# A change to a kernel

A Trainium2 kernel in Tile. Each change is traced through the code before it is run; then its result is given, and at the end why.

## The inputs

From the reference program:

~~~python
D_MODEL = 1024
BATCH = 1
SEQ = 256
DEPTH = 2
N_BRANCH = 4
W_BRANCH = 256
NORM_EPS = 1e-6
S5_GROUP = 16
S5_GROUPS = W_BRANCH // S5_GROUP
S5_STATE = 64
ATT_HEADS = 4
ATT_DIM = W_BRANCH // ATT_HEADS
IDX_HEADS = 4
IDX_DIM = 32
TOPK_MAX = 256
Q_BLOCK = 128
ROPE_THETA = 10000.0
RG_BLOCKS = 4
RG_BDIM = W_BRANCH // RG_BLOCKS
RG_C = 8.0
CONV_WIDTH = 4
RW_HEADS = 4
RW_DIM = W_BRANCH // RW_HEADS
RW_DECAY_LORA = 32
RW_A_LORA = 32
RW_GATE_LORA = 64
RW_GN_EPS = 64e-5
RW_WIDTHS = (W_BRANCH, W_BRANCH, W_BRANCH, RW_DECAY_LORA, RW_A_LORA, RW_GATE_LORA)
RW_COLS = 3 * W_BRANCH + RW_DECAY_LORA + RW_A_LORA + RW_GATE_LORA
IN_WIDTHS = (W_BRANCH,
             W_BRANCH, W_BRANCH, W_BRANCH,
             IDX_HEADS * IDX_DIM, IDX_DIM, IDX_HEADS,
             W_BRANCH, W_BRANCH,
             RW_COLS)
D_IN = 6 * W_BRANCH + IDX_HEADS * IDX_DIM + IDX_DIM + IDX_HEADS + RW_COLS
N_EXPERTS = 16
N_GROUPS = 4
EXP_PER_GROUP = N_EXPERTS // N_GROUPS
TOP_K = 2
~~~

The reference program's inputs, by name, type and shape:

~~~text
x: float32 [1, 256, 1024]
c: float32 [1, 1024]
positions: int32 [1, 256]
ada_w: float32 [2, 1024, 6144]
ada_b: float32 [2, 6144]
mix_norm_g: float32 [2, 1024]
w_in: float32 [2, 1024, 2596]
gate_w: float32 [2, 1024, 4096]
gate_b: float32 [2, 4096]
branch_w: float32 [2, 4, 256, 1024]
out_w: float32 [2, 1024, 1024]
s5_lam_re: float32 [2, 16, 64]
s5_lam_im: float32 [2, 16, 64]
s5_log_step: float32 [2, 16]
s5_b_re: float32 [2, 16, 64, 16]
s5_b_im: float32 [2, 16, 64, 16]
s5_c_re: float32 [2, 16, 16, 64]
s5_c_im: float32 [2, 16, 16, 64]
s5_d: float32 [2, 256]
s5_glu_w: float32 [2, 256, 256]
s5_glu_b: float32 [2, 256]
rg_conv_w: float32 [2, 4, 256]
rg_conv_b: float32 [2, 256]
rg_wr: float32 [2, 4, 64, 64]
rg_br: float32 [2, 4, 64]
rg_wi: float32 [2, 4, 64, 64]
rg_bi: float32 [2, 4, 64]
rg_lam: float32 [2, 256]
rw_mu: float32 [2, 896]
rw_w0: float32 [2, 256]
rw_w_up: float32 [2, 32, 256]
rw_a0: float32 [2, 256]
rw_a_up: float32 [2, 32, 256]
rw_g_up: float32 [2, 64, 256]
rw_k_k: float32 [2, 256]
rw_k_a: float32 [2, 256]
rw_r_k: float32 [2, 4, 64]
rw_gn_w: float32 [2, 256]
rw_gn_b: float32 [2, 256]
ffn_norm_g: float32 [2, 1024]
router_w: float32 [1024, 16]
router_b: float32 [16]
exp_w1: float32 [2, 16, 1024, 512]
exp_w3: float32 [2, 16, 1024, 512]
exp_w2: float32 [2, 16, 512, 1024]
final_norm_g: float32 [1024]
~~~

## The kernel

This version passes the check below. Parts that the changes do not touch are left out, as marked.

~~~python
import math
from contextlib import ExitStack
import numpy as np
import concourse.bass as bass
import concourse.tile as tile
from concourse import mybir
from concourse.bass import ds
F32 = mybir.dt.float32
BF16 = mybir.dt.bfloat16
I32 = mybir.dt.int32
F32R = mybir.dt.float32r
AF = mybir.ActivationFunctionType
OP = mybir.AluOpType
AX = mybir.AxisListType
ET = mybir.EngineType
P = 128
L, D, T = 2, 1024, 256
W = 256
KT = D // P
NE, NPAIR, DE = 16, 8, 512
# ... lines 21 to 23 left out
KEEP = 1
# ... lines 25 to 27 left out
PSB = dict(acc=3, mx=2, rw=3)
# ... lines 29 to 53 left out
def flat(ap):
    n = len(ap.shape)
    if n == 2:
        return ap
    names = " ".join("abcd"[: n - 1])
    return ap.rearrange(f"p {names} -> p ({names})")
def bc(ap, shape):
    return ap.to_broadcast(list(shape))
class Pages:
    def __init__(self, pool, name, n):
        self.tiles = [pool.tile([P, 2048], F32, tag=f"{name}{i}", name=f"{name}{i}") for i in range(n)]
        self.free_pages = list(range(n))
        self.slots = []
        self.used = {}
        self.owner = {}
    def page(self):
        i = self.free_pages.pop(0)
        return i
    def take(self, shape, dt=F32):
        n = 1
        for d in shape[1:]:
            n *= d
        k = (n + 511) // 512
        if k > 2:
            i = self.page()
            raw, own = self.tiles[i][:, 0:n], (i, None)
        else:
            got = None
            if k == 1:
                if not self.slots:
                    i = self.page()
                    self.used[i] = 0
                    self.slots += [(i, j) for j in range(4)]
                got = self.slots.pop(0)
            else:
                for q in self.slots:
                    if q[1] % 2 == 0 and (q[0], q[1] + 1) in self.slots:
                        got = q
                        self.slots.remove(q)
                        self.slots.remove((q[0], q[1] + 1))
                        break
                if got is None:
                    i = self.page()
                    self.used[i] = 0
                    self.slots += [(i, j) for j in range(2, 4)]
                    got = (i, 0)
            i, j = got
            self.used[i] += k
            raw, own = self.tiles[i][:, 512 * j:512 * j + n], (i, (j, k))
        if dt != F32:
            raw = raw.bitcast(dt)
            assert raw.shape[1] == n
        ap = raw
        if len(shape) > 2:
            names = "abcde"[: len(shape) - 1]
            ap = raw.rearrange(f"p ({' '.join(names)}) -> p {' '.join(names)}", **dict(zip(names, shape[1:])))
        self.owner[id(ap)] = (ap, own)
        return ap
    def free(self, *aps):
        for ap in aps:
            _, (i, s) = self.owner.pop(id(ap))
            if s is None:
# ... lines 116 to 119 left out
            self.used[i] -= k
            if not self.used[i]:
                self.slots = [q for q in self.slots if q[0] != i]
                self.free_pages.append(i)
def _emit(ctx, tc, I, out):
    nc = tc.nc
    V, S, G, PE = nc.vector, nc.scalar, nc.gpsimd, nc.tensor
    const = ctx.enter_context(tc.tile_pool(name="const", bufs=1))
    small = ctx.enter_context(tc.tile_pool(name="small", bufs=2))
    psp = ctx.enter_context(tc.tile_pool(name="psp", bufs=1, space=bass.MemoryType.PSUM))
    hH, hL = (const.tile([P, 2048], F32R, tag=n, name=n) for n in ("h_hi", "h_lo"))
    R = Pages(const, "ring", NR)
    M = Pages(const, "page", NM)
# ... lines 133 to 135 left out
    def sm(tag, shape, dt=F32, bufs=2):
        uid[0] += 1
        return small.tile(list(shape), dt, tag=tag, name=f"{tag}_{uid[0]}", bufs=bufs)
    def wt(tag):
        uid[0] += 1
        return small.tile([P, 1024], F32R, tag=tag, name=f"{tag}_{uid[0]}", bufs=NW)
    def pt(tag, shape):
        uid[0] += 1
        return psp.tile(list(shape), F32, tag=tag, name=f"{tag}_{uid[0]}", bufs=PSB[tag])
    order, loaded = [], {}
    state = dict(next=0, wide=False)
# ... lines 147 to 162 left out
    for l in range(L):
# ... lines 164 to 175 left out
        for pr in range(NPAIR + 1):
            if pr < NPAIR:
                order.extend((("w13", l, pr, kt), I["w13"][l, pr, kt], 2048) for kt in range(KT))
            if pr:
                order.extend((("w2", l, pr - 1, ft), I["w2"][l, pr - 1, ft], 2048) for ft in range(4))
    def issue():
        key, src, n = order[state["next"]]
        if n is None:
            state["next"] += 1
# ... lines 185 to 188 left out
        pages = R if R.free_pages else M if state["wide"] and len(M.free_pages) > state["keep"] else None
        if pages is None:
            return False
        state["next"] += 1
# ... lines 193 to 196 left out
    def ahead():
        while state["next"] < len(order):
            key = order[state["next"]][0]
            if state["wide"] and key[0] not in ("br", "out", "w13", "w2", "gate", "ada"):
                state["wide"] = False
# ... lines 202 to 207 left out
    def done(*keys):
        for key in keys:
            t, pages = loaded.pop(key)
# ... lines 211 to 215 left out
    def row(name, n):
        return bass.AP(tensor=I[name].tensor, offset=I[name].offset, ap=[[0, P], [1, n]])
# ... lines 218 to 225 left out
    pos_i = ct("pos_i", [P, 2], I32)
    nc.scalar.dma_start(pos_i, I["pos"])
    freq = ct("freq", [P, 48])
    nc.scalar.dma_start(freq, row("freq", 48))
    rtb = ct("rtb", [P, NE])
    nc.scalar.dma_start(rtb, row("router_b", NE))
# ... lines 232 to 234 left out
    G.iota(rel, pattern=[[1, P]], base=0, channel_multiplier=-1, allow_small_or_imprecise_dtypes=True)
    identr = ct("identr", [P, P], F32R)
    V.tensor_scalar(identr, rel, 0.0, None, op0=OP.is_equal)
    ident = identr.bitcast(F32)
    before = ct("before", [P, P], BF16)
    V.tensor_scalar(before, rel, 0.0, None, op0=OP.is_gt)
# ... lines 241 to 247 left out
    slots, t = ct("slots", [P, 2 * P], BF16), M.take([P, 2 * P])
    G.iota(t, pattern=[[1, 2 * P]], base=0, channel_multiplier=0, allow_small_or_imprecise_dtypes=True)
    V.tensor_copy(slots, t)
    M.free(t)
    si, ti = M.take([P, 64], I32), M.take([P, 64], I32)
    G.iota(ti, pattern=[[1, 64]], base=0, channel_multiplier=0)
# ... lines 254 to 262 left out
    for k in range(6):
        V.tensor_scalar(ti, si, k, None, op0=OP.logical_shift_right)
        V.scalar_tensor_tensor(lev[:, k], ti, 1.0, m2[:, 0], op0=OP.is_equal, op1=OP.mult)
    M.free(si, ti)
    code16 = ct("code16", [P, NE])
    G.iota(code16, pattern=[[-1, NE]], base=NE, channel_multiplier=0, allow_small_or_imprecise_dtypes=True)
    ebase = ct("ebase", [P, NE])
    for e0, b_ in ((0, 32), (8, 96)):
        G.iota(ebase[:, e0:e0 + 8], pattern=[[P, 8]], base=b_, channel_multiplier=0, allow_small_or_imprecise_dtypes=True)
    tie = ct("tie", [P, 4, 4])
    V.memset(tie, 0.0)
    for i in range(1, 4):
        V.memset(tie[:, i, 0:i], -TINY)
    CW = math.exp(-0.5) / 4.0
    cw_c = ct("cw_c", [P, 1])
    V.memset(cw_c, CW)
    def rsqrt(o, a, shape, tag):
        i = sm(tag + "i", shape, I32)
        t = sm(tag + "t", shape)
        V.tensor_scalar(i, a.bitcast(I32), 1, None, op0=OP.logical_shift_right)
        V.tensor_scalar(i, i, -1.0, float(0x5F3759DF), op0=OP.mult, op1=OP.add)
        y = i.bitcast(F32)
        for k in range(3):
            V.tensor_tensor(t, y, y, OP.mult)
            V.scalar_tensor_tensor(t, t, -0.5, a, op0=OP.mult, op1=OP.mult)
# ... lines 288 to 293 stand in the diff
            m, e = math.frexp(v)
            q = math.ldexp(math.floor(m * 2 ** bits), e - bits)
            res.append(q)
            v -= q
        return res + [v]
    def sincos(sn, cs, ang, shape):
        tmp = M.take([P, 6 * shape[1]])
        n, y, y2, p, q, m = (tmp[:, shape[1] * k:shape[1] * k + shape[1]] for k in range(6))
        V.tensor_scalar(n, ang, 2.0 / math.pi, ROUND, op0=OP.mult, op1=OP.add)
        V.tensor_scalar(n, n, -ROUND, None, op0=OP.add)
        cur = ang
        for c in split_const(math.pi / 2, 8, 4):
            V.scalar_tensor_tensor(y, n, -c, cur, op0=OP.mult, op1=OP.add)
            cur = y
        V.tensor_tensor(y2, y, y, OP.mult)
        V.tensor_scalar(p, y2, -1.9515295891e-4, 8.3321608736e-3, op0=OP.mult, op1=OP.add)
        V.tensor_tensor(p, p, y2, OP.mult)
        V.scalar_tensor_tensor(p, p, -1.6666654611e-1, y2, op0=OP.add, op1=OP.mult)
        V.tensor_tensor(p, p, y, OP.mult)
        V.tensor_tensor(p, p, y, OP.add)
        V.tensor_scalar(q, y2, 2.443315711809948e-5, -1.388731625493765e-3, op0=OP.mult, op1=OP.add)
        V.tensor_tensor(q, q, y2, OP.mult)
        V.scalar_tensor_tensor(q, q, 4.166664568298827e-2, y2, op0=OP.add, op1=OP.mult)
        V.tensor_tensor(q, q, y2, OP.mult)
        V.scalar_tensor_tensor(q, y2, -0.5, q, op0=OP.mult, op1=OP.add)
        V.tensor_scalar(q, q, 1.0, None, op0=OP.add)
# ... lines 320 to 338 left out
    def exp_acc(o, a, shape):
        n, y, p, x_ = (sm(f"ex{k}", shape, F32, 1) for k in range(4))
        i = sm("exi", shape, I32, 1)
# ... lines 342 to 355 left out
        V.tensor_scalar(p, p, 1.0, None, op0=OP.add)
        V.tensor_scalar(n, n, 127.0, 8388608.0, op0=OP.add, op1=OP.mult)
# ... lines 358 to 361 left out
        V.tensor_scalar(o, q, 2.0, None, op0=OP.add)
# ... lines 363 to 370 left out
        V.tensor_scalar(s, s, 4.0, None, op0=OP.add)
# ... lines 372 to 375 left out
    S.activation(cth, cin, AF.Tanh, scale=0.5)
    V.scalar_tensor_tensor(cth, cth, 1.0, cin, op0=OP.add, op1=OP.mult)
# ... lines 378 to 382 left out
    def ada(l, g, kt):
        early = (l, g) in EARLY
        if kt == 0:
# ... lines 386 to 388 left out
            part[l, g] = b, pt("acc", [P, 512]) if early else M.take([P, 2048])
# ... lines 390 to 395 left out
        else:
            for j in range(4):
                js = slice(512 * j, 512 * j + 512)
                if kt == 0:
                    S.activation(p[:, js], w[:, js], AF.Copy, scale=csil[:, kt, 0:1])
# ... lines 401 to 403 left out
        if kt == KT - 1:
            if not early:
                a, p = p, pt("acc", [P, 512])
# ... lines 407 to 418 left out
    def ada_rows(o, r, j0):
        for j in range(2):
            p = pt("mx", [P, 512])
            q = slice(32 * (j0 + j), 32 * (j0 + j) + 1)
            PE.matmul(p, ones_f[q, :], r[q, :], start=True, stop=True)
            S.activation(o[:, 512 * j:512 * j + 512], p, AF.Copy, scale=0.5)
    def mod_values(l, g, r):
        o = ada_cols(r)
        if g < 2:
            sh = sm(f"shift{g}", [P, KT])
            V.tensor_copy(sh, flat(o[:, 2 * g:2 * g + 2, :]))
            mod[l, "shift", g] = sh
        if g != 1:
            sc = sm(f"scale{g}", [P, KT])
            j = 2 if g == 0 else 0
            V.scalar_tensor_tensor(sc, flat(o[:, j:j + 2, :]), 1.0, col(l, "mix_g" if g == 0 else "ffn_g", 0, 8),
                                   op0=OP.add, op1=OP.mult)
            mod[l, "scale", g // 2] = sc
        if g == 0:
            M.free(r)
        else:
            mod[l, "rows", g - 1] = r
        if g == 2:
            rs, t = sm("rtws", [P, KT, NE], F32, 1), M.take([P, KT, NE])
            V.tensor_tensor(rs, rtw, bc(mod[l, "scale", 1][:, :, None], [P, KT, NE]), OP.mult)
            V.tensor_tensor(t, rtw, bc(mod[l, "shift", 1][:, :, None], [P, KT, NE]), OP.mult)
            p = pt("mx", [P, NE])
            for kt in range(KT):
                PE.matmul(p, ones_f, t[:, kt], start=kt == 0, stop=kt == KT - 1)
            rb = sm("rtwb", [P, NE], F32, 1)
            V.tensor_copy(rb, p)
            M.free(t)
            mod[l, "router"] = rs, rb
    def gate_rows(l, i):
        r = mod[l, "rows", i]
        o = M.take([P, 2, 512])
        ada_rows(flat(o), r, 2 * i)
        M.free(r)
        return flat(o), o
    def squares(ss, x, a, f):
        q = M.take([P, 512])
# ... lines 460 to 469 stand in the diff
    def norms(x):
        ss = square_sums()
        for a in range(2):
            for f in range(2):
                squares(ss, x, a, f)
        return [rstd(ss, a) for a in range(2)]
    def modT(x, rs, sc, sh, put):
        def one(kt, o, p):
            if kt % 2:
                S.activation(o, p, AF.Identity, scale=sc[:, kt:kt + 1], bias=sh[:, kt:kt + 1])
            else:
                V.tensor_scalar(o, p, sc[:, kt:kt + 1], sh[:, kt:kt + 1], op0=OP.mult, op1=OP.add)
        xh = [[M.take([P, 512]) for f in range(2)] for a in range(2)]
        for a in range(2):
            S.activation(xh[a][0], x[:, a, 0:512], AF.Copy, scale=rs[a])
            V.tensor_scalar(xh[a][1], x[:, a, 512:D], rs[a], None, op0=OP.mult)
        for k2 in range(KT // 2):
            p = pt("mx", [P, 2, T])
            for a in range(2):
                for k in range(2):
                    f = 2 * k2 + k
                    PE.transpose(p[:, k, P * a:P * a + P], xh[a][f // 4][:, f % 4 * P:f % 4 * P + P], ident)
            put(k2, p, one)
            if k2 % 2:
                M.free(xh[0][k2 // 2], xh[1][k2 // 2])
    def halves(hi, lo, a):
        S.activation(hi, a, AF.Copy)
        V.tensor_tensor(lo, a, hi.bitcast(F32), OP.subtract)
    def modT_halves(x, rs, sc, sh):
        def put(k2, p, one):
# ... lines 500 to 502 left out
            halves(hH[:, 512 * k2:512 * k2 + 512], hL[:, 512 * k2:512 * k2 + 512], flat(t))
            M.free(t)
        modT(x, rs, sc, sh, put)
    def hs(h, kt, a=None):
        return h[:, T * kt:T * kt + T] if a is None else h[:, T * kt + P * a:T * kt + P * a + P]
# ... lines 508 to 515 left out
    def three(p, kt, wh, wl, first, last, a=None):
        for i, (w, h) in enumerate(((wh, hH), (wh, hL), (wl, hH))):
            x_ = hs(h, kt, a)
            f = dict(start=first and i == 0, stop=last and i == 2)
            if a is None:
# ... lines 521 to 523 left out
    def feat_steps(p, key, nb):
        n = nb * P
        for k0, hi, lo in chunks(key, n):
            for b in range(nb):
                for k in range(4):
                    q = slice(n * k + P * b, n * k + P * b + P)
# ... lines 530 to 532 left out
    def feat_mm(key, nb):
        p = pt("acc", [P, nb, T])
        for _ in feat_steps(p, key, nb):
            pass
# ... lines 537 to 551 left out
    def prep():
# ... lines 553 to 565 left out
        V.tensor_tensor(ang[:, 96:96 + NS], flat(lim), eo[:, 0:NS], OP.mult)
# ... lines 567 to 569 left out
        exp_acc(flat(s5r), flat(a), sh)
# ... lines 571 to 590 left out
        log1p_twice(flat(rgsp), eo[:, NS:ne], t1, t2)
        V.tensor_scalar(lam, lam, -2.0, 0.0, op0=OP.mult, op1=OP.max)
        V.tensor_tensor(flat(rgsp), flat(rgsp), lam, OP.add)
# ... lines 594 to 597 left out
    def s5_tables(l, tabs):
        cs, sn = M.take([P, 8, T]), M.take([P, 8, T])
        tt = M.take([P, 8, P])
        G.memset(cs[:, :, 0:1], 1.0)
        G.memset(sn[:, :, 0:1], 0.0)
        ec, es = cs5[:, l], sn5[:, l]
        n = 1
        while n < T:
            t1, sh = tt[:, :, 0:n], [P, 8, n]
            ecb, esb = bc(ec[:, :, None], sh), bc(es[:, :, None], sh)
            c0, s0, c1, s1 = cs[:, :, 0:n], sn[:, :, 0:n], cs[:, :, n:2 * n], sn[:, :, n:2 * n]
            G.tensor_tensor(t1, s0, esb, OP.mult)
            G.tensor_tensor(c1, c0, ecb, OP.mult)
            G.tensor_tensor(c1, c1, t1, OP.subtract)
            G.tensor_tensor(t1, c0, esb, OP.mult)
            G.tensor_tensor(s1, s0, ecb, OP.mult)
            G.tensor_tensor(s1, s1, t1, OP.add)
            if 2 * n < T:
                e2 = sm("s5e2", [P, 2, 8])
                t2 = sm("s5t2", [P, 8])
                G.tensor_tensor(t2, es, es, OP.mult)
                G.tensor_tensor(e2[:, 0], ec, ec, OP.mult)
                G.tensor_tensor(e2[:, 0], e2[:, 0], t2, OP.subtract)
                G.tensor_tensor(t2, ec, es, OP.mult)
                G.tensor_scalar(e2[:, 1], t2, 2.0, None, op0=OP.mult)
                ec, es = e2[:, 0], e2[:, 1]
            n *= 2
            yield
        M.free(tt)
        tabs += [cs, sn]
    B2, C8 = [P, 2, T], [P, 8, 64]
    def others(l, m, tabs, brs):
        dp = {}
        yield from dsa_in(l, dp)
        u, X, gt = M.take(B2), M.take(B2), M.take(B2)
        for b, o in enumerate((u, X, gt)):
            S.activation(o, feat_mm(("fm", l, b), 2), AF.Copy)
            yield
        state["fill"] = True
        yield from dsa(l, dp, brs)
        while not tabs:
            yield
        yield from s5(l, u, m, tabs, brs)
        yield from rglru(l, X, gt, m, brs)
    def idb(j):
        return ident[64 * j:64 * j + 64, 64 * j:64 * j + 64]
    def each(lhs, rhs):
        p = pt("rw", C8)
        for c in range(8):
            for j in range(2):
                q = slice(64 * j, 64 * j + 64)
                PE.matmul(p[q, c, :], lhs(q, c), rhs(q, c), start=True, stop=True)
        return p
    def rwkv(l, m, brs):
# ... lines 652 to 654 left out
        for b in range(4):
# ... lines 656 to 658 left out
            for h in range(nb):
                S.activation(z[:, h], p[:, h], AF.Copy, scale=mu1[:, 2 * b + h:2 * b + h + 1])
                S.activation(F[:, h], p[:, h], AF.Copy, scale=col(l, "mu", 2 * b + h))
# ... lines 662 to 669 left out
        S.activation(lt[32:64], lo[32:64], AF.Copy)
        S.activation(lt[64:128], lo[64:128], AF.Tanh, scale=0.5)
        S.activation(lt[64:128], lt[64:128], AF.Copy, scale=0.5, bias=0.5)
# ... lines 673 to 686 left out
        for h in range(2):
            S.activation(d[:, h], p[:, h], AF.Tanh, scale=0.5, bias=hb[:, h:h + 1])
        p = lora(32, 64)
        for h in range(2):
            S.activation(av[:, h], p[:, h], AF.Tanh, scale=0.5, bias=hb[:, 2 + h:3 + h])
        p = lora(64, 128)
        S.activation(g, p, AF.Copy)
        M.free(lt)
        yield
        S.activation(d, d, AF.Tanh, scale=CW, bias=cw_c)
        V.tensor_scalar(d, d, 1.0, None, op0=OP.add)
# ... lines 698 to 704 left out
        V.tensor_tensor_scan(flat(Pc), flat(d), flat(d1), 0.0, OP.mult, OP.add)
        M.free(d, d1)
        V.reciprocal(Pi, Pc)
        S.activation(av, av, AF.Copy, scale=0.5, bias=0.5)
        kk, sq = M.take(B2), M.take(B2)
        for h in range(2):
            S.activation(kk[:, h], k[:, h], AF.Copy, scale=col(l, "k_k", h))
# ... lines 712 to 720 left out
        rsqrt(rn, n2, [P, 8], "rk")
# ... lines 722 to 724 left out
        for a in range(2):
            for h in range(2):
                o = 4 * a + 2 * h
                PE.transpose(pb[:, h, P * a:P * a + P], flat(rb[:, o:o + 2]), ident)
# ... lines 729 to 732 left out
        for h in range(2):
            S.activation(kp[:, h], av[:, h], AF.Identity, scale=col(l, "k_a", h), bias=ka[:, h:h + 1])
# ... lines 735 to 741 left out
        be = M.take(C8)
        V.tensor_tensor(flat(be), flat(kk), flat(av), OP.mult)
# ... lines 744 to 753 left out
        PE.matmul(flat(pbo), blk1, flat(bo), start=True, stop=True)
        V.tensor_tensor(bo, v, pbo, OP.mult)
        yield
        def tok(src):
            p = each(lambda q, c: src[q, c, :], lambda q, c: idb(q.start // 64))
            o = M.take(C8)
            S.activation(o, p, AF.Copy)
            return o
        prods = []
        for src in (be, ke):
            o = M.take([P, 8, 2, 64])
            for h in range(2):
                p = pt("rw", [P, 4, 2, 64])
                for c in range(4):
                    for j in range(2):
                        q = slice(64 * j, 64 * j + 64)
                        PE.matmul(p[q, c], src[q, 4 * h + c, :], ar[q, 4 * h + c], start=True, stop=True)
                V.tensor_tensor(o[:, 4 * h:4 * h + 4].rearrange("p c m t -> p c (m t)"),
                                p.rearrange("p c m t -> p c (m t)"),
                                bc(flat(m2)[:, None, :], [P, 4, 128]), OP.mult)
# ... lines 774 to 797 left out
        for kx in range(1, 6):
# ... lines 799 to 803 left out
            S.activation(Wm, p, AF.Copy)
# ... lines 805 to 815 left out
        for c in range(4):
            its = [(4 * h + c, h, slice(64 * j, 64 * j + 64)) for h in range(2) for j in range(2)]
            p = pt("rw", [P, 2, 64])
            for i, h, q in its:
                if St is not None:
                    PE.matmul(p[q, h, :], ar[q, i, 0, :], St[q, h, :], start=True, stop=False)
                PE.matmul(p[q, h, :], AK[q, i, 0, :], v_t[q, i, :], start=St is None, stop=True)
            Rn = rus[:, 0]
            S.activation(Rn, p, AF.Copy, scale=-1.0)
# ... lines 825 to 829 left out
            S.activation(U, p, AF.Copy)
            yield
            S2 = None
            if c < 3:
# ... lines 834 to 839 left out
                if St is None:
# ... lines 841 to 845 left out
            for i, h, q in its:
                PE.matmul(p[q, h, :], AB[q, i, 1, :], U[q, h, :], start=True, stop=False)
                if St is not None:
                    PE.matmul(p[q, h, :], ar[q, i, 1, :], St[q, h, :], start=False, stop=False)
                PE.matmul(p[q, h, :], AK[q, i, 1, :], v_t[q, i, :], start=False, stop=True)
            S.activation(yr.rearrange("p (h c) t -> p h c t", h=2)[:, :, c, :], p, AF.Copy)
# ... lines 852 to 854 left out
        mean, var, rs = sm("rwmu", [P, 8]), sm("rwvar", [P, 8]), sm("rwrs", [P, 8])
# ... lines 856 to 862 left out
        rsqrt(rs, var, [P, 8], "rk")
        V.tensor_tensor(yr, yr, bc(rs[:, :, None], C8), OP.mult)
# ... lines 865 to 869 left out
        for h in range(2):
            S.activation(o[:, h], pv[:, h], AF.Identity, scale=col(l, "gn_w", h), bias=col(l, "gn_b", h))
# ... lines 872 to 874 left out
        brs[3] = o
    def dsa_in(l, o):
        vt = M.take([P, 2, W])
        iw = sm("dsiw", [P, 2, 4])
        z1 = [M.take([P, 8, 2, 32]) for _ in range(2)]
        z2 = [M.take([P, 5, 2, 16]) for _ in range(2)]
        for b, n in enumerate(TM):
            p = pt("acc", [P, 2, n])
# ... lines 883 to 887 left out
            for a in range(2):
                if b == 0:
                    S.activation(flat(z2[a]), p[:, a, 0:160], AF.Copy)
                    V.tensor_copy(iw[:, a], p[:, a, 160:164])
                elif b < 3:
                    S.activation(flat(z1[a][:, 4 * b - 4:4 * b]), p[:, a], AF.Copy)
            if b == 3:
                S.activation(vt, p, AF.Copy)
            yield
        o.update(vt=vt, iw=iw, z1=z1, z2=z2)
    def dsa(l, o, brs):
# ... lines 899 to 901 left out
        for a in range(2):
# ... lines 903 to 918 left out
            ta = slice(P * a, P * a + P)
            p = pt("mx", [P, 2, P])
            PE.transpose(p[:, 0, :], z2f[:, 0:128], ident)
            PE.transpose(p[:, 1, :], flat(ikr), ident)
            S.activation(iqT[:, ta], p[:, 0], AF.Copy)
            S.activation(ikT[:, ta], p[:, 1], AF.Copy)
# ... lines 925 to 928 left out
            S.activation(qT[:, :, ta], p[:, 0:2], AF.Copy)
            S.activation(kT[:, :, ta], p[:, 2:4], AF.Copy)
# ... lines 931 to 933 left out
        for a in range(2):
            n = P * (a + 1)
            ta = slice(P * a, P * a + P)
# ... lines 937 to 950 left out
            dg = slice(n - P, n)
            G.affine_select(sc[:, dg], sc[:, dg], pattern=[[-1, P]], base=0, channel_multiplier=1,
                            compare_op=OP.is_ge, fill=MASKED)
# ... lines 954 to 961 left out
            G.affine_select(s2[:, dg], s2[:, dg], pattern=[[-1, P]], base=0, channel_multiplier=1,
                            compare_op=OP.is_ge, fill=-BIG)
# ... lines 964 to 976 left out
            for i in range(4):
                S.activation(lf[:, i, :n], lf[:, i, :n], AF.Exp, scale=0.125, bias=mx[:, i:i + 1], accum_out=su[:, i:i + 1])
            V.reciprocal(su, su)
            for i in range(4):
                S.activation(lf[:, i, :n], lf[:, i, :n], AF.Copy, scale=su[:, i:i + 1])
            yield
            pts = []
            for b in range(a + 1):
# ... lines 985 to 988 left out
                S.activation(e, p, AF.Copy)
# ... lines 990 to 999 left out
            S.activation(o[:, :, ta], po, AF.Copy)
# ... lines 1001 to 1003 left out
        brs[1] = o
    def gelu2(o, y):
        q = M.take(B2)
        S.activation(q, y, AF.Square)
        S.activation(q, q, AF.Copy, scale=0.044715, bias=1.0)
        V.tensor_tensor(q, q, y, OP.mult)
        S.activation(q, q, AF.Tanh, scale=math.sqrt(2.0 / math.pi))
        V.scalar_tensor_tensor(o, q, 1.0, y, op0=OP.add, op1=OP.mult)
        M.free(q)
    def s5(l, u, m, tabs, brs):
        cs, sn = tabs
# ... lines 1015 to 1028 left out
        py = pt("mx", B2)
        for blk in range(2):
            ww = []
            for j in range(4 * blk, 4 * blk + 4):
                q = slice(32 * (j % 4), 32 * (j % 4) + 32)
# ... lines 1034 to 1038 left out
                z, z2, w = (M.take(B2) for _ in range(3))
# ... lines 1040 to 1074 left out
        for h in range(2):
            S.activation(o[:, h], pg[:, h], AF.Tanh, scale=0.25, bias=hb[:, h:h + 1])
        V.scalar_tensor_tensor(o, o, 1.0, g2, op0=OP.add, op1=OP.mult)
        V.tensor_scalar(o, o, 0.25, None, op0=OP.mult)
        M.free(g2, cs, sn)
        brs[0] = o
        yield
    def rglru(l, X, gt, m, brs):
        xc = M.take(B2)
        for h in range(2):
            S.activation(xc[:, h], X[:, h], AF.Identity, scale=col(l, "conv_w", 6 + h), bias=col(l, "conv_b", h))
# ... lines 1086 to 1091 left out
        for nm, o0 in (("rg_wr", 0), ("rg_wi", 2)):
            w = m(nm).rearrange("p (b c) -> p b c", b=2)
            p = pt("mx", B2)
            for b in range(2):
                for j in range(2):
                    q = slice(64 * j, 64 * j + 64)
                    PE.matmul(p[q, b, :], w[q, b, :], xc[q, b, :], start=True, stop=True)
            t = M.take(B2)
            for h in range(2):
                S.activation(t[:, h], p[:, h], AF.Tanh, scale=0.5, bias=rghb[:, l, o0 + h:o0 + h + 1])
# ... lines 1102 to 1104 left out
        for h in range(2):
            S.activation(tr[:, h], tr[:, h], AF.Tanh, scale=rgsp[:, l, h:h + 1], bias=rgsp[:, l, h:h + 1])
        Rr = M.take(B2)
        V.tensor_scalar(Rr, tr, 1.0, None, op0=OP.add)
# ... lines 1109 to 1111 left out
        V.scalar_tensor_tensor(xc, ti_, 1.0, xc, op0=OP.add, op1=OP.mult)
# ... lines 1113 to 1121 left out
        V.scalar_tensor_tensor(o, o, 0.5, g2, op0=OP.mult, op1=OP.mult)
        M.free(gt, g2)
        brs[2] = o
    s3 = [P, 2, NE]
    def fill(l, brs, mix):
        ts, gates, late = {}, 0, 1
        for key in fill_plan(l):
# ... lines 1129 to 1131 left out
            elif key[0] == "br":
                n = key[2]
                while brs[n] is None:
                    yield
                yield from merge(key, brs[n], ts, mix, gates == 16 and late)
                M.free(brs[n])
                late += gates == 16
            else:
                dp, n = key[2:]
                gates += 1
                while len(M.free_pages) < state["spare"] and not M.slots:
                    yield
                t = ts[n, dp] = M.take(B2)
                p = pt("acc", B2)
                yield from feat_steps(p, key, 2)
                for b in range(2):
                    i = 8 * n + 2 * dp + b
                    S.activation(t[:, b], p[:, b], AF.Tanh, scale=0.5, bias=hgb[:, l, i:i + 1])
    def merge(key, br, ts, mix, late):
# ... lines 1151 to 1154 left out
        for dp in range(4):
            p = pt("acc", B2)
# ... lines 1157 to 1170 left out
            t = ts.pop((key[2], dp))
# ... lines 1172 to 1178 left out
    def mix_halves(mix, dp):
        q = slice(512 * dp, 512 * dp + 512)
        halves(hH[:, q], hL[:, q], flat(mix[dp]))
        M.free(mix[dp])
    def out_proj(l, x):
        keys = [("out", l, k2) for k2 in range(4)]
        gate1, g1 = gate_rows(l, 0)
        rs, rb = mod[l, "router"]
        lg = sm("molg", s3, F32, 1)
        banks, ends, ss, plg = {}, [M.take([P, D]) for _ in range(2)], sm("ss", [P, 2, 2]), pt("mx", [P, 2, NE])
# ... lines 1189 to 1193 left out
        def product(h, k2, tiles, wh, wl):
            for a in tiles:
                if k2 == 0:
                    banks[a, h] = pt("acc", [P, 512])
# ... lines 1198 to 1202 left out
        def add(a, h):
            xT, xh = M.take([P, 4, P]), ends[a]
            hs = slice(512 * h, 512 * h + 512)
# ... lines 1206 to 1209 left out
            S.activation(xh[:, hs], x[:, a, hs], AF.Square, accum_out=ss[:, h, a:a + 1])
# ... lines 1211 to 1214 left out
            for c in range(4):
                PE.matmul(plg[:, a], xT[:, c], rs[:, 4 * h + c], start=a + h + c == 0, stop=a + h + c == 5)
            M.free(xT)
        todo = [(h, k2, (0, 1)) for h in range(2) for k2 in range(4)]
        after = {4: [(add, 0, 0)], 5: [(add, 1, 0)]}
        nxt = halved(*todo[0][:2])
        for i, (h, k2, tiles) in enumerate(todo):
# ... lines 1222 to 1229 left out
        s0, r = ss[:, 0], sm("rstd", [P, 2])
        V.tensor_tensor(s0, s0, ss[:, 1], OP.add)
        V.tensor_scalar(s0, s0, 1.0 / D, 1e-6, op0=OP.mult, op1=OP.add)
        rsqrt(r, s0, [P, 2], "rs")
        for a in range(2):
            V.scalar_tensor_tensor(lg[:, a], plg[:, a], r[:, a:a + 1], rb, op0=OP.mult, op1=OP.add)
        S.activation(lg, lg, AF.Tanh, scale=0.5)
        for a, xh in enumerate(ends):
            q = slice(D * a, D * a + D)
            S.activation(hH[:, q], x[:, a], AF.Copy, scale=r[:, a:a + 1])
            S.activation(xh, x[:, a], AF.Copy, scale=r[:, a:a + 1])
# ... lines 1241 to 1251 left out
    def route(l, lg):
        sg, bi = sm("mosg", s3, F32, 1), sm("mobi", s3, F32, 1)
        V.tensor_scalar(sg, lg, 0.5, 0.5, op0=OP.mult, op1=OP.add)
# ... lines 1255 to 1260 left out
        V.tensor_reduce(flat(gs), pairs, AX.X, OP.max)
# ... lines 1262 to 1265 left out
        V.tensor_scalar(gh, flat(gr), 0.0, None, op0=OP.is_equal)
        oh = sm("mooh", [P, 2, 2, NE], F32, 1)
        ghb, g4 = bc(gh[:, :, None], [P, 8, 4]), [oh[:, i].rearrange("p a (g e) -> p (a g) e", e=4) for i in range(2)]
        mb = sm("momb", s3, BF16)
        V.scalar_tensor_tensor(mb.rearrange("p a (g e) -> p (a g) e", e=4), er, 1.0, ghb, op0=OP.is_le, op1=OP.mult)
        for i in range(2):
            V.scalar_tensor_tensor(g4[i], er, float(i), ghb, op0=OP.is_equal, op1=OP.mult)
# ... lines 1273 to 1284 left out
        sid, wts = sm("mosid", [P, 2, 2]), sm("mow", [P, 2, 2])
        V.tensor_tensor(t4, oh, bc(sl[:, None], sh4), OP.mult)
        V.tensor_reduce(sid, t4, AX.X, OP.add)
        cnt, sel = sm("mocnt", [P, NE], F32, 1), sm("mosel", [P, 3, NPAIR], F32, 1)
        regi = sm("moregi", [P, NPAIR + 1], I32)
        V.tensor_copy(cnt, pk[:, 2])
        V.tensor_scalar(sel[:, 0], cnt[:, 8:16], 32.0, None, op0=OP.is_gt)
        V.tensor_scalar(regi[:, 0:NPAIR], sel[:, 0], 1024.0, None, op0=OP.mult)
# ... lines 1293 to 1295 left out
        V.tensor_reduce(sel[:, 0, 0:1], flat(sel[:, 1:3]), AX.X, OP.max)
        V.tensor_copy(regi[:, NPAIR:NPAIR + 1], sel[:, 0, 0:1])
        dn, u4 = sm("modn", [P, 2], F32, 1), M.take([P, 2, 2, NE])
        V.tensor_tensor(u4, oh, bc(sg[:, None], sh4), OP.mult)
        V.tensor_reduce(wts, u4, AX.X, OP.add)
        M.free(u4)
        V.tensor_tensor(dn, wts[:, 0], wts[:, 1], OP.add)
        V.reciprocal(dn, dn)
        V.tensor_tensor(wts, wts, bc(dn[:, None, :], [P, 2, 2]), OP.mult)
        used, ok = sm("mowu", [P, 2, 2]), sm("mook", [P, 1])
        V.tensor_scalar(ok, sel[:, 0, 0:1], -1.0, 1.0, op0=OP.mult, op1=OP.add)
        V.tensor_scalar(used, wts, ok, None, op0=OP.mult)
        return oh, sid, wts, used, regi
    def swiglu(h1, h3):
        a, b = M.take([P, 512]), M.take([P, 512])
        S.activation(a, h1, AF.Tanh, scale=0.5)
        V.scalar_tensor_tensor(b, a, 1.0, h1, op0=OP.add, op1=OP.mult)
        V.tensor_tensor(b, b, h3, OP.mult)
        M.free(a)
        return b
    def turn(b, tag="rw"):
        p = pt(tag, [P, 4, P])
        for c in range(4):
            PE.transpose(p[:, c, :], b[:, P * c:P * c + P], ident)
        gT = M.take([P, 4, P])
        S.activation(gT, p, AF.Copy)
        M.free(b)
        return gT
    def gather(l, pp, sid, wts, o):
        sc, sh = mod[l, "scale", 1], mod[l, "shift", 1]
        both = wt("whi")
        oh, ohT = (both[:, o:o + 512].rearrange("p (a s) -> p a s", a=2) for o in (0, 512))
        sp = sid
        if pp:
            sp = sm("mosp", [P, 2, 2])
            V.tensor_scalar(sp, sid, -256.0 * pp, None, op0=OP.add)
        for a in range(2):
            V.tensor_scalar(oh[:, a], slots, sp[:, 0, a:a + 1], None, op0=OP.is_equal)
            V.scalar_tensor_tensor(oh[:, a], slots, sp[:, 1, a:a + 1], oh[:, a].bitcast(F32), op0=OP.is_equal, op1=OP.add)
        xg = o["xg"] = M.take([P, KT, 2 * P])
        for kt in range(KT):
            p = pt("mx", [P, 2 * P])
            for i, (a, h) in enumerate(((0, hH), (0, hL), (1, hH), (1, hL))):
                PE.matmul(p, h[:, D * a + P * kt:D * a + P * kt + P], oh[:, a], start=i == 0, stop=i == 3)
            if kt % 2:
                S.activation(xg[:, kt], p, AF.Identity, scale=sc[:, kt:kt + 1], bias=sh[:, kt:kt + 1])
            else:
                V.tensor_scalar(xg[:, kt], p, sc[:, kt:kt + 1], sh[:, kt:kt + 1], op0=OP.mult, op1=OP.add)
            yield
        cw, t = M.take([P, 2, 2 * P]), M.take([P, 2, 2 * P])
# ... lines 1346 to 1352 stand in the diff
            for a in range(2):
                PE.matmul(p[:, i, P * a:P * a + P], oh[:, a, P * i:P * i + P], identr, start=True, stop=True)
        S.activation(ohT, p, AF.Copy)
        p = pt("rw", [P, 2])
        for i in range(2):
            for a in range(2):
                PE.matmul(p[:, i:i + 1], cw[:, a, P * i:P * i + P], ones_f[:, 0:1], start=a == 0, stop=a == 1)
        V.tensor_copy(w, p)
        M.free(t, cw)
    def combine(x, oh, yh, yl, ss=None):
        for a in range(2):
            for f in range(2):
                fs = slice(512 * f, 512 * f + 512)
                p = pt("acc", [P, 512])
                for y in (yh, yl):
                    PE.matmul(p, oh[:, P * a:P * a + P], y[:, fs], start=y is yh, stop=y is yl)
# ... lines 1369 to 1375 stand in the diff
            steps = None
            if i == 0:
                o = packs[pp] = {}
                steps = gather(l, pp, sid, used, o)
            rv = nc.values_load(regi[0:1, pr:pr + 1], engines=[ET.PE], min_val=0, max_val=1024,
                                skip_runtime_bounds_check_because="it is 1024 times a comparison's result")
            offs = regs[pr] = (rv, 0, 0, 1024)
            hh = [pt("rw" if i else "acc", [P, 512]) for _ in range(2)]
            for kt in range(KT):
                if steps:
                    next(steps)
                xg = packs[pp]["xg"]
                w = get(("w13", l, pr, kt))
                for f in range(2):
                    for g in range(4):
                        PE.matmul(hh[f][32 * g:32 * g + 32, :], xg[:, kt, P * i + 32 * g:P * i + 32 * g + 32],
                                  w[:, ds(offs[g] + 512 * f, 512)], start=kt == 0, stop=kt == KT - 1)
                done(("w13", l, pr, kt))
            if steps:
# ... lines 1395 to 1400 stand in the diff
            gT = turn(hidden.pop(pr), "acc" if i else "rw")
            yp = [pt("mx", [P, 512]) for _ in range(2)]
            for ft in range(4):
                w = get(("w2", l, pr, ft))
                for f in range(2):
                    for g in range(4):
                        PE.matmul(yp[f][32 * g:32 * g + 32, :], gT[:, ft, 32 * g:32 * g + 32],
# ... lines 1408 to 1413 stand in the diff
                V.scalar_tensor_tensor(t, yp[f], o["w"][:, i:i + 1], gate2[:, fs], op0=OP.mult, op1=OP.mult)
                halves(yh[:, fs], yl[:, fs], t)
                M.free(t)
# ... lines 1417 to 1435 stand in the diff
        def put(k2, p, one):
            for k in range(2):
                one(2 * k2 + k, hT[:, 2 * k2 + k], p[:, k])
        modT(x, rs, mod[l, "scale", 1], mod[l, "shift", 1], put)
        comb, t = sm("decb", s3, F32, 1), sm("det", s3, F32, 1)
        for a in range(2):
            V.tensor_scalar(comb[:, a], oh[:, 0, a], wts[:, 0, a:a + 1], None, op0=OP.mult)
            V.scalar_tensor_tensor(comb[:, a], oh[:, 1, a], wts[:, 1, a:a + 1], comb[:, a], op0=OP.mult, op1=OP.add)
        code = sm("deco", [P, 1], F32, 1)
        V.memset(code, float(NE))
        with tc.For_i(0, NPAIR, 1) as it:
            for s_ in range(2):
                cc, oe, wc = sm("decc", [P, 1], F32, 1), sm("deoe", [P, NE], F32, 1), sm("dewc", [P, 2], F32, 1)
                V.tensor_scalar(cc, code, -8.0 * s_, None, op0=OP.add)
                V.tensor_scalar(oe, code16, cc, None, op0=OP.is_equal)
                V.tensor_tensor(t, comb, bc(oe[:, None, :], s3), OP.mult)
                V.tensor_reduce(wc, t, AX.X, OP.add)
                for a in range(2):
                    hh = [pt("acc", [P, 512]) for _ in range(2)]
                    for kt in range(KT):
                        w = M.take([P, 1024])
                        nc.sync.dma_start(w, I["w13"][l, ds(it, 1), kt, :, 1024 * s_:1024 * s_ + 1024].rearrange("o p c -> (o p) c"))
                        for f in range(2):
# ... lines 1459 to 1465 stand in the diff
                        nc.sync.dma_start(w, I["w2"][l, ds(it, 1), ft, :, 1024 * s_:1024 * s_ + 1024].rearrange("o p c -> (o p) c"))
                        for f in range(2):
                            PE.matmul(yp[f], gT[:, ft], w[:, 512 * f:512 * f + 512], start=ft == 0, stop=ft == 3)
                        M.free(w)
                    M.free(gT)
                    for f in range(2):
                        y = M.take([P, 512])
                        fs = slice(512 * f, 512 * f + 512)
                        V.tensor_tensor(y, yp[f], gate2[:, fs], OP.mult)
                        V.scalar_tensor_tensor(x[:, a, fs], y, wc[:, a:a + 1], x[:, a, fs], op0=OP.mult, op1=OP.add)
                        M.free(y)
            V.tensor_scalar(code, code, -1.0, None, op0=OP.add)
# ... lines 1478 to 1483 stand in the diff
    for l in range(L):
        modT_halves(x, rs, mod[l, "scale", 0], mod[l, "shift", 0])
        def m(name):
            o, n = MAT[name]
# ... lines 1488 to 1495 stand in the diff
            steps += 1
# ... lines 1497 to 1503 stand in the diff
        state["wide"], state["keep"] = True, KEEP
        for _ in fl:
            pass
        done(("mats", l))
        for dp in range(4):
            mix_halves(mix, dp)
# ... lines 1510 to 1523 stand in the diff
    o = {}
    o["c"] = f("c").reshape(KT, P).T
    o["x"] = f("x").reshape(T, D)
    o["pos"] = f("positions").reshape(2, P).T
    o["ada_w"] = f("ada_w").reshape(L, KT, P, 3, 2048).transpose(0, 3, 1, 2, 4)
    o["ada_b"] = f("ada_b").reshape(L, 3, 4, 512)
    w = f("w_in")
    u, q, k, v, iq, ik, iw, rx, rg, rw = np.split(w, np.cumsum([256, 256, 256, 256, 128, 32, 4, 256, 256]), axis=-1)
    def feat(a, nb):
        n = a.shape[-1] // nb
        return a.reshape(L, KT, P, nb, n).transpose(0, 3, 2, 1, 4).reshape(L, nb, P, KT * n)
    rwp = np.zeros((L, 4, P, 2048), np.float32)
    rwp[:, :3] = feat(rw[..., :768], 3)
    rwp[:, 3, :, :1024] = feat(rw[..., 768:], 1)[:, 0]
    o["w_rw"] = rwp
    tm = np.zeros((L, 4, P, 2048), np.float32)
    for b, a in enumerate((np.concatenate([iq, ik, iw], axis=-1), q, k, v)):
        tm[:, b, :, :KT * a.shape[-1]] = feat(a, 1)[:, 0]
    o["w_tm"] = tm
    o["w_fm"] = np.stack([feat(a, 1)[:, 0] for a in (u, rx, rg)], axis=1)
    gw = f("gate_w").reshape(L, KT, P, 4, 4, 256)
    o["gate_w"] = gw.transpose(0, 4, 3, 2, 1, 5).reshape(L, 4, 4, P, 2048)
    o["branch_w"] = f("branch_w").reshape(L, 4, 2, P, D).transpose(0, 1, 3, 2, 4).reshape(L, 4, P, 2048)
    o["out_w"] = f("out_w").reshape(L, 4, 2, P, D).transpose(0, 1, 3, 2, 4).reshape(L, 4, P, 2048)
    w1 = f("exp_w1").reshape(L, 2, NPAIR, KT, P, DE)
    w3 = f("exp_w3").reshape(L, 2, NPAIR, KT, P, DE)
    o["w13"] = np.stack([w1, w3], axis=0).transpose(1, 3, 4, 5, 2, 0, 6).reshape(L, NPAIR, KT, P, 2048)
    o["w2"] = f("exp_w2").reshape(L, 2, NPAIR, 4, P, D).transpose(0, 2, 3, 4, 1, 5).reshape(L, NPAIR, 4, P, 2048)
    o["router_w"] = f("router_w").reshape(KT, P, NE).transpose(1, 0, 2)
    o["router_b"] = f("router_b")
    o["final_g"] = f("final_norm_g")
# ... lines 1555 to 1594 left out
def kernel(**inputs):
# ... lines 1596 to 1599 left out
    I = {k[3:]: nc.dram_tensor(k, a.shape, mybir.dt.from_np(a.dtype), kind="ExternalInput").ap() for k, a in arrays.items()}
    out = nc.dram_tensor("out", (T, D), F32, kind="ExternalOutput").ap()
# ... lines 1602 to 1604 left out
    return r.results[0]["out"].reshape(1, T, D)
~~~

## The check

Each version is built for the chip and then run in the instruction-level simulator with its race detector on. The run must end, and the outputs must be finite and agree with the reference within bounds. A version can fail by a data race, a semaphore race, a deadlock, NaN or inf, wrong values, a read of memory that it has not written, or a refusal by the build. The simulator fills memory that was never written with NaN and refuses most reads of bytes that still belong to an earlier tile. Tile gives a tile its slot at its first write; tiles of one tag take their slots in the order in which the code first writes them, while other ready work may be reordered; a deadlock over slots is found when the kernel is built.

## Change 1, to the kernel above

~~~diff
--- before.py
+++ after.py
@@ -288,6 +288,20 @@
             nx = o if k == 2 else sm(tag + f"y{k}", shape)
             V.scalar_tensor_tensor(nx, t, 1.5, y, op0=OP.add, op1=OP.mult)
             y = nx
+    def rsqrt1(o, a, tag):
+        i, t, h = sm(tag + "i", [P, 1], I32), sm(tag + "t", [P, 1]), sm(tag + "h", [P, 1])
+        V.tensor_scalar(i, a.bitcast(I32), 1, None, op0=OP.logical_shift_right)
+        V.tensor_scalar(h, a, -0.5, None, op0=OP.mult)
+        V.tensor_scalar(i, i, -1.0, float(0x5F3759DF), op0=OP.mult, op1=OP.add)
+        y = i.bitcast(F32)
+        for k in range(3):
+            V.tensor_scalar(t, y, y, h, op0=OP.mult, op1=OP.mult)
+            nx = o if k == 2 else sm(tag + f"y{k}", [P, 1])
+            V.scalar_tensor_tensor(nx, t, 1.5, y, op0=OP.add, op1=OP.mult)
+            y = nx
+    def mean_square(t, s0, s1, u):
+        V.tensor_scalar(u, s0, 1.0 / D, 1e-6, op0=OP.mult, op1=OP.add)
+        V.scalar_tensor_tensor(t, s1, 1.0 / D, u, op0=OP.mult, op1=OP.add)
     def split_const(v, bits, parts):
         res = []
         for k in range(parts - 1):
@@ -460,10 +474,9 @@
         S.activation(q, x[:, a, 512 * f:512 * f + 512], AF.Square, accum_out=ss[a][:, f:f + 1])
         M.free(q)
     def rstd(ss, a):
-        t, r = sm(f"ss1{a}", [P, 1]), sm(f"rstd{a}", [P, 1])
-        V.tensor_tensor(t, ss[a][:, 0:1], ss[a][:, 1:2], OP.add)
-        V.tensor_scalar(t, t, 1.0 / D, 1e-6, op0=OP.mult, op1=OP.add)
-        rsqrt(r, t, [P, 1], "rs1")
+        t, r, u = sm(f"ss1{a}", [P, 1]), sm(f"rstd{a}", [P, 1]), sm("ssu", [P, 1])
+        mean_square(t, ss[a][:, 0:1], ss[a][:, 1:2], u)
+        rsqrt1(r, t, "rs1")
         return r
     def square_sums():
         return [sm(f"ss{a}", [P, 2]) for a in range(2)]
@@ -1346,7 +1359,7 @@
         for a in range(2):
             V.tensor_scalar(t[:, a], slots, sp[:, 0, a:a + 1], wts[:, 0, a:a + 1], op0=OP.is_equal, op1=OP.mult)
             V.tensor_scalar(cw[:, a], slots, sp[:, 1, a:a + 1], wts[:, 1, a:a + 1], op0=OP.is_equal, op1=OP.mult)
-        G.tensor_tensor(cw, cw, t, OP.add)
+        V.tensor_tensor(cw, cw, t, OP.add)
         p, w = pt("rw", [P, 2, 2 * P]), sm("moslw", [P, 2])
         o.update(oh=ohT, w=w)
         for i in range(2):
@@ -1369,7 +1382,8 @@
                 V.tensor_tensor(x[:, a, fs], x[:, a, fs], p, OP.add)
                 if ss:
                     squares(ss, x, a, f)
-    def experts(l, x, oh, sid, wts, used, regi, gate2):
+    scaled = {}
+    def experts(l, x, oh, sid, wts, used, regi, gate2, beside):
         packs, regs, hidden, outs = {}, {}, {}, {}
         def first(pr):
             i, pp = pr % 2, pr // 2
@@ -1395,6 +1409,11 @@
                 next(steps, None)
             else:
                 M.free(xg)
+            if pr == NPAIR - 1:
+                ov = nc.values_load(regi[0:1, NPAIR:NPAIR + 1], min_val=0, max_val=1,
+                                    skip_runtime_bounds_check_because="it is a comparison's result")
+                with tc.If(ov > 0):
+                    dense(l, x, oh, wts, gate2)
             hidden[pr] = swiglu(hh[0], hh[1])
         def second(pr):
             i, o, offs = pr % 2, packs[pr // 2], regs.pop(pr)
@@ -1408,6 +1427,8 @@
                                   w[:, ds(offs[g] + 512 * f, 512)], start=ft == 0, stop=ft == 3)
                 done(("w2", l, pr, ft))
             M.free(gT)
+            if pr == NPAIR - 1:
+                combine(x, *outs.pop(pr - 1))
             yh, yl = wt("wlo"), wt("wlo")
             for f in range(2):
                 fs, t = slice(512 * f, 512 * f + 512), M.take([P, 512])
@@ -1417,19 +1438,31 @@
             outs[pr] = o["oh"][:, i], yh, yl
         first(0)
         for pr in range(NPAIR):
+            if pr == NPAIR - 4:
+                state["keep"] = KEEP + 3
+            if pr == NPAIR - 3:
+                for _ in beside:
+                    pass
+                if l + 1 == L:
+                    fin = scaled["g"] = flat(M.take([P, 2, 512]))
+                    nc.scalar.dma_start(fin, row("final_g", D))
             if pr + 1 < NPAIR:
                 first(pr + 1)
-            if pr:
-                combine(x, *outs.pop(pr - 1))
-            if pr == NPAIR - 1:
-                ov = nc.values_load(regi[0:1, NPAIR:NPAIR + 1], min_val=0, max_val=1,
-                                    skip_runtime_bounds_check_because="it is a comparison's result")
-                with tc.If(ov > 0):
-                    dense(l, x, oh, wts, gate2)
+                if pr:
+                    combine(x, *outs.pop(pr - 1))
             second(pr)
         ss = square_sums()
         combine(x, *outs.pop(NPAIR - 1), ss)
-        return [rstd(ss, a) for a in range(2)]
+        if l + 1 < L:
+            return [rstd(ss, a) for a in range(2)]
+        rs = [None] * 2
+        for a, n in ((0, 2), (1, 1)):
+            for f in range(n):
+                fs = slice(512 * f, 512 * f + 512)
+                scaled[a, f] = M.take([P, 512])
+                V.tensor_tensor(scaled[a, f], x[:, a, fs], fin[:, fs], OP.mult)
+            rs[a] = rstd(ss, a)
+        return rs
     def dense(l, x, oh, wts, gate2):
         rs = norms(x)
         hT = M.take([P, KT, T])
@@ -1459,7 +1492,7 @@
                             PE.matmul(hh[f], hT[:, kt, P * a:P * a + P], w[:, 512 * f:512 * f + 512],
                                       start=kt == 0, stop=kt == KT - 1)
                         M.free(w)
-                    gT = turn(swiglu(hh[0], hh[1]))
+                    gT = turn(swiglu(hh[0], hh[1]), "acc")
                     yp = [pt("mx", [P, 512]) for _ in range(2)]
                     for ft in range(4):
                         w = M.take([P, 1024])
@@ -1478,6 +1511,7 @@
         M.free(hT)
     x = get(("x",))
     rs = norms(x)
+    tables = {l: [] for l in range(L)}
     for kt in range(KT):
         ada(0, 0, kt)
     prep()
@@ -1488,8 +1522,8 @@
             return get(("mats", l))[:, o:o + n]
         brs, mix = [None] * 4, {}
         state["fill"], state["spare"] = False, SPARE
-        tabs = []
-        chains = [rwkv(l, m, brs), others(l, m, tabs, brs), s5_tables(l, tabs)]
+        tabs = tables[l]
+        chains = [rwkv(l, m, brs), others(l, m, tabs, brs)] + ([] if tabs else [s5_tables(l, tabs)])
         fl = fill(l, brs, mix)
         steps = 0
         while chains:
@@ -1497,7 +1531,7 @@
             for c in list(chains):
                 if next(c, chains) is chains:
                     chains.remove(c)
-                if state["fill"] and len(chains) < 3:
+                if state["fill"] and tabs:
                     for _ in range(FILL[min(steps // 8, 6)]):
                         next(fl, None)
         state["spare"] = 0
@@ -1510,14 +1544,15 @@
         lg = out_proj(l, x)
         oh, sid, wts, used, regi = route(l, lg)
         gate2, g2 = gate_rows(l, 1)
-        rs = experts(l, x, oh, sid, wts, used, regi, gate2)
+        rs = experts(l, x, oh, sid, wts, used, regi, gate2, s5_tables(l + 1, tables[l + 1]) if l + 1 < L else ())
         M.free(g2)
-    fin = flat(M.take([P, 2, 512]))
-    nc.scalar.dma_start(fin, row("final_g", D))
     for a in range(2):
         for f in range(2):
             fs = slice(512 * f, 512 * f + 512)
-            V.scalar_tensor_tensor(x[:, a, fs], x[:, a, fs], rs[a], fin[:, fs], op0=OP.mult, op1=OP.mult)
+            if a and f:
+                V.scalar_tensor_tensor(x[:, a, fs], x[:, a, fs], rs[a], scaled["g"][:, fs], op0=OP.mult, op1=OP.mult)
+            else:
+                S.activation(x[:, a, fs], scaled[a, f], AF.Copy, scale=rs[a])
             nc.sync.dma_start(out[P * a:P * a + P, fs], x[:, a, fs])
 def layout(i):
     f = lambda n: np.asarray(i[n])
~~~

### Trace

**Step 1. Hunks in order.**
- `rsqrt1`: [P,1] tiles under tags `rs1i`, `rs1t`, `rs1h`, `rs1y0`, `rs1y1`. `mean_square`: two vector ops.
- `rstd`: uses both, with new tag `ssu`.
- `gather`: the `cw` add moves from GpSimd to VectorE.
- `experts`: new argument `beside` and new dict `scaled`.
- `first(7)`: receives the `ov` load and the `If` with `dense`.
- `second(7)`: receives `combine` of pair 6.
- Pair loop: `keep` rises at pr=4; at pr=5 come the next layer's tables or the `final_g` load.
- Tail of `experts`: three prescaled tiles in the last layer.
- `dense`: `turn` uses tag `acc`.
- Main loop: `tables`, two or three chains, new fill condition, `ScalarE` final scaling.

**Step 2. Does `rsqrt1` compute the same value?** Before: t=y·y, then t=(−0.5t)·a, then (t+1.5)·y. Now `h` = −0.5a and `V.tensor_scalar(t, y, y, h, op0=OP.mult, op1=OP.mult)` gives y·y·h, the same quantity. The two pointer scalars `y` and `h` are both fp32 [P,1]. The Trainium skill's vector engine page asks that two such scalars share a dtype, and they do (`y = i.bitcast(F32)`). The first shift reads `a.bitcast(I32)` as `rsqrt` does. Trip k=0 reads `i` and writes `rs1y0`; k=1 writes `rs1y1`; k=2 writes `o`. Each tile is written before it is read, and Tile orders same-engine dependencies. With two slots per tag, the a=0 and a=1 calls overlap without needing a third.

**Step 3. `mean_square`.** u = s0/D + 1e-6, then t = s1/D + u. That equals (s0+s1)/D + eps. `ss[a]` columns 0 and 1 are both filled by `accum_out=ss[a][:, f:f + 1]` before `rstd`. Closed.

**Step 4. The `cw` add.** Both inputs and the output are SBUF tiles from M, written by VectorE just above. In-place elementwise addition at equal addresses is legal. No remaining reader depends on GpSimd.

**Step 5. Is `dense` correct at its new place?** The order is now pr=6: `first(7)` with `dense`, `combine(5)`, `second(6)`; pr=7: `second(7)` with `combine(6)`. `dense` begins with `norms(x)`, so x must still be the pre-expert value when the branch is taken. `ok` is 1 − flag and `used = wts*ok`, so with flag 1 each `o["w"]` is 0. Every `yh`/`yl` is then 0, and combines before or after it add zero. `dense` receives the real `wts`. Moving it earlier changes no sum.

**Step 6. PSUM slots across the `If`.** In `first(7)`, i=1, so `hh` holds two of three `rw` slots until `swiglu` after the branch. Inside `dense`, `hh` takes two `acc`, `turn(...,"acc")` the third, `yp` the two `mx`. Could another `acc` tile be live? `combine(5)` is written after `first(7)`; `combine(4)` and `turn(hidden.pop(5),"acc")` ended in pr=5 and have their readers (vector add, scalar copy) written earlier. So three of three suffice. In the second trip over `a`, `hh` waits for `swiglu` and `turn` readers that precede it. No cycle. After the branch `turn` of pair 6 takes the third `rw`.

**Step 7. `combine(6)` inside `second(7)`.** `yp` holds both `mx` slots; `combine` uses only `acc` and writes x. Its vector adds precede the reads of `yp` in code and do not need them. `outs.pop(pr - 1)` with pr=7 pops pair 6, stored by `second(6)`. For pr=1..6 the loop combines pairs 0..5; the tail combines 7. Each pair is combined once. At pair 7, `wt("wlo")` now comes after pair 6's readers, so fewer `wlo` tiles are live than before. The `oh` of pack 3 serves pairs 6 and 7, and no newer `whi` is requested.

**Step 8. Pages for the tables.** Are there enough M pages at pr=5? `s5_tables` takes cs and sn, 2048 floats each, two whole pages, plus tt of 1024, half a page, freed at the end. `keep` becomes 4 at pr=4, and `issue` takes a weight page from M only while `len(M.free_pages) > state["keep"]`. `first(5)` and `second(4)` release twelve weights before pr=5, plus pack 2's `xg`. M pages among them are not reissued until more than four are free. After the tables, two remain beyond part-used pages: `xg` of pack 3 takes one, and `first(7)` frees it before `dense`. Then hT takes a page and the four `xh` halves a page; `xh` goes back before the loop, where w, swiglu halves and gT fit in it with the loose slots. NM and the lines of `done` are left out, so the exact total cannot be formed; the printed reservation agrees with the demand. In the last layer `fin` takes half a page and the scaled tiles three slots, which is less than the tables. `keep` is set back to KEEP by the printed assignment in the next layer.

**Step 9. Tables in layer 1.** `tables[1]` is filled by running the generator to its end, so `tabs += [cs, sn]` executes. `cs5[:, l]`, `sn5[:, l]` are indexed by layer; `prep` runs before both layers. Chains then hold two members, `while not tabs` passes, and `s5` frees the same objects whose ids are in `owner`. The `s5e2` and `s5t2` tags have two slots, and each doubling needs only the previous `e2` and the new one. In layer 0 `tabs` fills on the ninth visit; `state["fill"]` is set by `others` at about the eighth. The fill start barely shifts in either layer, and cs/sn were held from the first step before as well.

**Step 10. Final scaling.** All four `combine` blocks precede the products, so x is complete. `scaled[0,0]`, `[0,1]`, `[1,0]` hold x·g; block (1,1) uses `scaled["g"]`. `S.activation(..., AF.Copy, scale=rs[a])` multiplies by a [P,1] fp32 operand. Result x·g·rs everywhere. `rs[a]` is set for both a. `rstd` tags: `dense` may take one slot of `rstd0`, the tail the other; the earlier user in `modT_halves` is finished. `M.free(g2)` touches only gate2.

**Step 11. Registers and the load of `ov`.** `regi` is written in `route`, long before `first(7)`. `regs[6]` and `regs[7]` both cross the branch, whereas before only `regs[7]` did; one more PE register is small, though the allocator's limit is not shown. `oh`, `wts`, `gate2` are live there. `dense` is a later closure, bound before `experts` is called.

**Step 12. Weighing.** No fault was found. The riskiest access is the read of `hh` in `rw` after the branch, closed by `turn(swiglu(hh[0], hh[1]), "acc")`, which keeps the branch out of `rw`. The remaining doubt is the unseen page total. The forecast is a pass.

Verdict before the run: it passes the check (chance of passing: 83 in 100).

### Result

The version passed the check. It also gave the right result on a Trainium2 chip.

## Why change 1 passed

A near version deadlocked:

~~~text
DeadlockException: Deadlock detected!
Tile rw_571_5460 (needed by I-5327, BassTileConditionalBlock from kernel.py::1415) is waiting for a slot of tag 'rw' of pool 'psp' (bufs=3); only 2 of that tag's slots are held (by rw_539_5249, rw_540_5250), but this control-flow block can't start until as many are free as its body uses.
If the tiles on a line above must be live at the same time, raise bufs= for their tag or give some of them another tag.
  line 1637, in kernel: with tile.TileContext(nc) as tc:
~~~

From that version to this one:

~~~diff
--- before.py
+++ after.py
@@ -1493,5 +1493,5 @@
                                       start=kt == 0, stop=kt == KT - 1)
                         M.free(w)
-                    gT = turn(swiglu(hh[0], hh[1]))
+                    gT = turn(swiglu(hh[0], hh[1]), "acc")
                     yp = [pt("mx", [P, 512]) for _ in range(2)]
                     for ft in range(4):
~~~

The weak point is the move of `dense` into `first`, ahead of `hidden[pr] = swiglu(hh[0], hh[1])`. For pair 7, `hh = [pt("rw" if i else "acc", [P, 512]) for _ in range(2)]` has two of the three `rw` slots live across the `If`, and only the `swiglu` after the block frees them.

The near version differs only in `turn(swiglu(hh[0], hh[1]))`, whose default tag is `rw`. Its message names two held tiles, `rw_539_5249` and `rw_540_5250`, whose numbers fit this `hh` (the printed code numbers 30 tiles between it and the waiting `rw_571_5460`, the first `turn` of `dense`), and says that the control-flow block cannot start until as many slots are free as its body uses. That entry rule comes from the message. The holders are freed only behind the block, so nothing can move.

`turn(swiglu(hh[0], hh[1]), "acc")` leaves the body with no `rw` tile. It now uses `acc` (two for `hh`, one for `turn`) and `mx`. Earlier users of those tags have their readers written before the block, so all can be free at entry.

In the old place, before `second(7)`, `first(7)` had already run its `swiglu`, so the default tag was safe there. The values hold as well: with the flag set, `used` is zero, so moving `dense` among the combines adds nothing twice.

The trace in hindsight. The forecast was right. Step 6 decided it, and step 12 named the line; step 6 counted slots without the message's rule that the whole block waits at entry.

Step 7 is false in "fewer `wlo` tiles are live than before": the old loop also ran `combine(6)` before `second(7)`, so the count is unchanged.

Step 8's fit rested on the left-out NM and `done`. The clean build settles the page doubt of step 8 and the register doubt of step 11. Step 9's "about the eighth" rested on left-out lines.

To carry over. When a conditional block moves, list the pool slots that are live across it and freed only behind it, and check, tag by tag, that the slots its body still has to take can all be free at its entry.
